# A change to a kernel

A Trainium2 kernel in raw Bass. Each change is traced through the code before it is run; then its result is given, and at the end why.

## The inputs

From the reference program:

~~~python
D_MODEL = 1024
BATCH = 1
SEQ = 512
DEPTH = 1
HEAD_DIM = 64
NSA_HEADS = D_MODEL // (2 * HEAD_DIM)
NSA_KV_GROUPS = max(1, NSA_HEADS // 4)
NSA_HPG = NSA_HEADS // NSA_KV_GROUPS
NSA_CMP_LEN = 32
NSA_CMP_STRIDE = 16
NSA_CMP_HID = 128
NSA_SEL_BLOCK = 64
NSA_SEL_TOP = 16
NSA_WINDOW = 512
NSA_Q_CHUNK = 64
MOBA_HEADS = D_MODEL // (2 * HEAD_DIM)
MOBA_BLOCK = 256
MOBA_TOP = 3
MOBA_Q_CHUNK = 32
N_EXPERTS = 32
TOP_K = 4
D_FF = 1024
SWIGLU_LIMIT = 7.0
SWIGLU_ALPHA = 1.702
MOE_BLOCK = 128
EPS = 1e-6
NEG = -1e30
FORCE_SCORE = 1e4
NSA_W = NSA_HEADS * HEAD_DIM
NSA_KV_W = NSA_KV_GROUPS * HEAD_DIM
MOBA_W = MOBA_HEADS * HEAD_DIM
MIX_W = NSA_W + MOBA_W
IN_WIDTHS = (NSA_W, NSA_KV_W, NSA_KV_W, NSA_KV_W, NSA_KV_W, NSA_KV_W, NSA_KV_W,
             3 * NSA_HEADS, MOBA_W, MOBA_W, MOBA_W)
IN_W = sum(IN_WIDTHS)
_gather_blocks = jax.vmap(jax.vmap(lambda blocks, idx: blocks[idx]))
CONV_C = 1024
CONV_W = 31
FOX_HEADS = 16
FOX_HD = 64
Q_BLOCK = 128
def setup_inputs(seed=0):
    out = dict(first_inputs(seed))
    for name, value in second_inputs(seed + 1).items():
        if name != "x":
            out[name + "_2"] = value
    return out
def setup_inputs(seed=0):
    import zlib
    import numpy as np
    out = dict(_drawn_inputs(seed))
    spreads = {}
    factors = {'ln1_g': 7.255,
     'ln2_g': 2.974,
     'nsa_q_gain': 8.0,
     'nsa_k_gain': 8.0,
     'moba_q_gain': 8.0,
     'moba_k_gain': 8.0,
     'router_b': 3.07,
     'exp_b1': 7.301,
     'exp_b2': 34.404,
     'norm1_g_2': 3.031,
     'conv_ln_g_2': 19.917,
     'conv_ln_b_2': 21.136,
     'normf_g_2': 8.233,
     'conv_b_2': 8.0,
     'norm2_g_2': 7.295}
    for name, (base, spread) in spreads.items():
        noise = np.random.default_rng([zlib.crc32(name.encode()), seed]).standard_normal(out[name].shape)
        drawn = base * np.exp(spread * noise) if base else spread * noise
        out[name] = jnp.asarray(drawn.astype(out[name].dtype))
    for name, factor in factors.items():
        out[name] = (out[name] * factor).astype(out[name].dtype)
    return out
~~~

## The kernel

This version passes the check below. Parts that the changes do not touch are left out, as marked.

~~~python
import math
from contextlib import ExitStack
import concourse.bass as bass
from concourse import mybir
F32 = mybir.dt.float32
F32R = mybir.dt.float32r
BF16 = mybir.dt.bfloat16
U32 = mybir.dt.uint32
I32 = mybir.dt.int32
ALU = mybir.AluOpType
ACT = mybir.ActivationFunctionType
AX = mybir.AxisListType.X
P = 128
D = 1024
S = 512
NT = S // P
KC = D // P
HD = 64
AUG = HD + 2
EPS = 1e-6
NEG = -1e30
W = 512
# ... lines 23 to 29 left out
N_EXP, TOP_K, FF = 32, 4, 1024
MAX_BLOCKS = (S * TOP_K + N_EXP * (P - 1)) // P
CONV_W = 31
FOX_HEADS = 16
PEER_HEADS, PEER_TOPK, PEER_KEYS = 8, 16, 128
# ... lines 35 to 65 left out
    at, cols = 0, []
# ... lines 67 to 74 left out
        self.eng, self.sem, self.n, self.base = eng, sem, 0, 0
# ... lines 76 to 90 left out
class Env:
    def __init__(self, nc, ctx, d):
# ... lines 93 to 99 left out
        self.w_used = ctx.enter_context(nc.semaphore("w_used"))
        self.a_used = ctx.enter_context(nc.semaphore("a_used"))
        self.users, self.of_pe, self.of_dve = [], [], []
        self.used = self.used_dve = 0
    def const(self, name, rows=P):
        at, n = CONST_COLS[name]
        return self.consts[0:rows, at:at + n]
# ... lines 107 to 109 left out
    def load(self, sp, w, c0, cols, by_dve=False):
# ... lines 111 to 117 left out
        own, sem = (self.of_dve, self.a_used) if by_dve else (self.of_pe, self.w_used)
# ... lines 119 to 123 left out
    def arrived(self, pe):
# ... lines 125 to 129 left out
def stage(nc, name, held=()):
    ctx = ExitStack()
    sb = lambda n, shape, dt=F32: ctx.enter_context(nc.sbuf_tensor(f"{name}_{n}", shape, dt))
    ps = lambda n, shape, dt=F32: ctx.enter_context(nc.psum_tensor(f"{name}_{n}", shape, dt))
    sems = list(held)
    def sem(n):
        sems.append(nc.alloc_semaphore(f"{name}_{n}"))
        return sems[-1]
# ... lines 138 to 144 left out
class Pieces:
    def __init__(self, env, name, ctx):
        nc, at = env.nc, env.ring_at
        self.env = env
# ... lines 149 to 152 left out
        self.hi_done, self.lo_done, self.used, self.summed = (nc.alloc_semaphore(f"{name}_{n}") for n in ("hi_done", "lo_done", "used", "summed"))
# ... lines 154 to 161 left out
    def load(self, sp, w, half, c0, cols=W, by_dve=False):
# ... lines 163 to 170 left out
        own, sem = (self.of_dve, self.summed) if by_dve else (self.of_pe, self.used)
        own.append((i, parts, cols))
        self.users.append((sem, len(own)))
    def load_tile(self, sp, w, c0, cols=W, by_dve=False):
        for half in range(2):
# ... lines 176 to 178 left out
    def round(self, act):
        m = self.rounds
        self.rounds += 1
        i, parts, cols = self.of_pe[m]
# ... lines 183 to 186 left out
        self.env.nc.scalar.activation(self.hi[:, m % RAW, 0:n], self.raw[:, i % RAW, 0:n], ACT.Copy).then_inc(self.hi_done, 1)
# ... lines 188 to 190 left out
        i, parts, cols = self.of_pe[m]
# ... lines 192 to 196 left out
        i, parts, cols = self.of_pe[self.rounds]
# ... lines 198 to 208 left out
        i, parts, cols = self.of_pe[m]
# ... lines 210 to 220 left out
        i, parts, cols = self.of_pe[m]
# ... lines 222 to 224 left out
        i, parts, cols = self.of_dve[self.sums]
# ... lines 226 to 228 left out
def product(nc, out, lhs, rhs, start, stop):
    nc.tensor.matmul(out, lhs[0], rhs[0], start=start, stop=False)
    nc.tensor.matmul(out, lhs[0], rhs[1], start=False, stop=False)
    return nc.tensor.matmul(out, lhs[1], rhs[0], start=False, stop=stop)
def keep_busy(nc, env, bank, n):
    for i in range(n):
        nc.tensor.matmul(bank, env.const("ident"), env.consts[:, 0:W], start=True, stop=True)
# ... lines 236 to 242 stand in the diff
            if t in before:
                before[t]()
            if half == 0 and freed is not None:
                pe.wait_ge(freed, n_freed + t + 1)
            for k in range(4):
# ... lines 248 to 255 stand in the diff
                last.then_inc(self.done, 1)
            if after is not None:
# ... lines 258 to 266 stand in the diff
        else:
            eng.wait_ge(self.pieces.used, self.ends[j])
FRONT = (2, 0, 3, 1)
LATER = tuple(range(4, 12))
# ... lines 271 to 273 left out
def modulate_op(env, pieces, dve, step, mod, c_act, n, half, k, at):
    own = mod[:, ada_tile(LATER[n])]
    if k == 0:
        pieces.now = pieces.take_raw(dve)
# ... lines 278 to 283 left out
class Small:
    def __init__(self, nc, ctx):
        sb = lambda n, shape: ctx.enter_context(nc.sbuf_tensor(f"small_{n}", shape, F32))
# ... lines 287 to 296 left out
def first_norm(env, mod, c_act, ht, z, pieces, acc, small):
    nc, d = env.nc, env.d
    ctx, sb, ps, sem = stage(nc, "ada")
    ON_DVE, ON_PE = ((0, 1, 2), (4, 5, 6)), ((3,), (7,))
    B_SCALE, G_AT = KC, 2 * KC
    with ctx:
# ... lines 303 to 305 left out
        own = lambda n: mod[:, n * W:(n + 1) * W]
# ... lines 307 to 346 left out
        def _(act):
# ... lines 348 to 358 left out
            for t in range(2):
                nc.scalar.activation(normed(t), env.x[:, t, :], ACT.Copy, scale=rstd[:, t:t + 1]).then_inc(normed_act, 1)
            for n in range(2 * NT):
                q, t = n // NT, n % NT
                act.wait_ge(turn, n + 1)
                nc.scalar.activation(x_t[:, 4 * q:4 * q + 4, t * P:(t + 1) * P], turned[:, t, :].rearrange("p (k c) -> p k c", k=4), ACT.Copy).then_inc(moved, 1)
# ... lines 365 to 455 left out
                    last = nc.tensor.matmul(col_ps[:, n, 2, j:j + 1], own(n)[:, j * P:(j + 1) * P], env.const("ones")[:, 0:1], start=True, stop=True)
# ... lines 457 to 460 left out
                    nc.tensor.matmul(turned[:, 0, :], env.const("ident"), env.consts[:, 0:W], start=True, stop=True)
# ... lines 462 to 470 left out
                        last = nc.tensor.transpose(turned[:, t, i * P:(i + 1) * P], normed(t)[:, (4 * q + i) * P:(4 * q + i + 1) * P], env.const("ident"))
# ... lines 472 to 478 left out
            nc.tensor.transpose(gb_ps, gb_rows[:], env.const("ident")[0:3 * KC, 0:3 * KC]).then_inc(gb_turn, 1)
# ... lines 480 to 496 left out
def project_and_compress(env, mod, c_act, ht, z, kct, vc, gs, pieces, acc, small):
    nc, d = env.nc, env.d
    ctx, sb, ps, sem = stage(nc, "in1", small.semaphores)
    gains, pos, w2, landed, small_landed, a_landed = small.gains, small.pos, small.w2, small.landed, small.small_landed, small.a_landed
    PAIRS = CMP_LEN // 2
    with ctx:
# ... lines 503 to 519 left out
        cols = [min(W, IN1 - c) for c in range(0, IN1, W)]
        tiles = Tiles(nc, pieces, acc, done)
# ... lines 522 to 556 left out
                    last = nc.tensor.transpose(turned[:, n % 2, t * P:(t + 1) * P], twice[:, n, t].rearrange("p r e -> p (r e)"), env.const("ident"))
# ... lines 558 to 585 left out
                    last = nc.tensor.transpose(kps[0:AUG, g, :], kc[0:N_CMP, g, :], env.const("ident")[0:N_CMP, 0:N_CMP])
# ... lines 587 to 605 left out
        def _(act):
# ... lines 607 to 616 left out
            for q, j in enumerate(ORDER):
# ... lines 618 to 633 left out
                for i in of_tile(j):
                    act.wait_ge(summed, i + 1)
                    cut = ms[:, :, first_ms(i):first_ms(i) + parts[i][1]]
                    nc.scalar.activation(cut, cut, ACT.Sqrt, bias=eps[:], scale=1.0 / HD).then_inc(root, 1)
# ... lines 638 to 645 left out
        def _(dve):
            chain = Chain(dve, chain_s)
            def sum_half(i):
                n, half = i // 2, i % 2
                own = mod[:, ada_tile(LATER[n])]
# ... lines 651 to 657 left out
            def keep_high(n):
                dve.wait_ge(turn, n + 1)
                nc.vector.tensor_copy(kvt[high, n // GROUPS, n % GROUPS, 0:S - 1], turned[high, n % 2, 1:S]).then_inc(high_moved, 1)
# ... lines 661 to 708 left out
            for q, j in enumerate(ORDER):
# ... lines 710 to 715 left out
                if q == 0:
                    for n in range(2 * GROUPS):
                        c0 = (C_KC, C_VC)[n // GROUPS] + n % GROUPS * HD
                        nc.vector.tensor_copy(twice[:, n], z[:, :, c0:c0 + HD].unsqueeze(2).to_broadcast([P, NT, 2, HD])).then_inc(doubled, 1)
# ... lines 720 to 740 left out
                if q == 4:
                    dve.wait_ge(kturn, 1)
                    for g in range(GROUPS):
                        chain.also(nc.vector.tensor_copy(kct[0:AUG, g, :], kps[0:AUG, g, :]))
                    chain.wait()
class Head:
# ... lines 747 to 753 stand in the diff
    UNITS, STEPS = 2 * NT, 2 * NT * len(heads)
    with ctx:
        part = lambda a, n: env.spare[:, a * S:(a + n) * S].rearrange("p (u s) -> p u s", u=n)
        qt, kt, prob, probt = part(0, 4), part(4, 4), part(8, 2), part(10, 2)
        zeros = env.spare[:, 12 * S:12 * S + D]
        rows = sb("rows", [P, 4, NT, AUG])
        nmax = sb("nmax", [P, 2, NT]); rsum = sb("rsum", [P, 2, 2, NT]); wgt = sb("wgt", [P, 3, NT])
        o1 = sb("o1", [P, NT, HD]); o2 = sb("o2", [P, NT, HD])
        cs = sb("cs", [P, NT, N_CMP]); cmax = sb("cmax", [P, NT]); csum = sb("csum", [P, NT]); ct = sb("ct", [P, S])
# ... lines 763 to 771 stand in the diff
        for i, head in enumerate(heads):
            base.append(len(number))
            for what in head.operands:
                number[i, what] = len(number)
            versions.append((versions[-1] if versions else 0) + (1 if head.k else 0))
        n_cmp = lambda i: sum(1 for h in heads[:i] if h.cmp)
        q_place = lambda i, u: i % 2 * 2 + (u if len(heads[i].q) == 2 else 0)
        k_place = lambda i, u: versions[i] % 2 * 2 + u
        moves_before = lambda i: base[i] + len(heads[i].operands) + n_cmp(i - 1 if i else 0)
        turn_of = lambda i: base[i] + len(heads[i].operands) + n_cmp(i) + (len(heads[i + 1].operands) if i + 1 < len(heads) else 0)
        first_move = lambda i, m: m if i == 0 else base[i] + n_cmp(i - 1) + m
        step = lambda g: (g // UNITS, g % UNITS // 2, g % 2)
        turn_bank = lambda i, m: tq if i else (tq[:], pt[:, 0, :], pt[:, 1, :], cps[:])[m]
        @block.sync
# ... lines 786 to 791 stand in the diff
                sp.dma_start(fill.rearrange("(b p) n -> p b n", p=P), zeros.unsqueeze(1).to_broadcast([P, n, D])).then_inc(filled, 16)
# ... lines 793 to 798 stand in the diff
                for m, (kind, u) in enumerate(head.operands):
                    n = base[i] + m
# ... lines 801 to 803 left out
                    src, col, aug = (zq, head.q[u], head.aug_q[u]) if kind == "q" else (zk, head.k[u], head.aug_k[u])
                    nc.gpsimd.tensor_copy(rows[:, n % 4, :, 0:HD], src[:, :, col:col + HD]).then_inc(prep, 1)
                    nc.gpsimd.tensor_copy(rows[:, n % 4, :, HD:AUG], aug).then_inc(prep, 1)
        @block.tensor
        def _(pe):
            def operand(i, m):
                n = base[i] + m
                pe.wait_ge(prep, 2 * n + 2)
                if i:
                    pe.wait_ge(tq_moved, first_move(i, m))
                for t in range(NT):
                    last = nc.tensor.transpose(turn_bank(i, m)[0:AUG, t * P:(t + 1) * P], rows[:, n % 4, t, :], ident)
                last.then_inc(tq_turn, 1)
# ... lines 817 to 823 stand in the diff
            def turn(g):
                i, t, u = step(g)
                pe.wait_ge(exped, g + 1)
                for k in range(t + 1):
                    last = nc.tensor.transpose(pt[:, g % 2, k * P:(k + 1) * P], prob[:, g % 2, k * P:(k + 1) * P], ident)
# ... lines 829 to 846 left out
            def cmp_turn(i):
                pe.wait_ge(c_exp, n_cmp(i) + 1)
                pe.wait_ge(tq_moved, turn_of(i))
                for t in range(NT):
                    last = nc.tensor.transpose(tq[0:N_CMP, t * P:(t + 1) * P], cs[:, t, :], ident)
                last.then_inc(tq_turn, 1)
            def cmp_value(i):
                pe.wait_ge(tq_moved, turn_of(i) + 1)
                for t in range(NT):
# ... lines 856 to 863 stand in the diff
            score(1)
            for g in range(STEPS):
                i, n = g // UNITS, g % UNITS
                turn(g)
                if g + 2 < STEPS:
                    score(g + 2)
                if g:
# ... lines 871 to 877 stand in the diff
                if n == 6 and heads[i].cmp:
                    cmp_turn(i)
# ... lines 880 to 883 left out
        def _(act):
            def operand_out(i, m):
                act.wait_ge(tq_turn, first_move(i, m) + 1)
# ... lines 887 to 901 stand in the diff
                if n == 5 and heads[i].cmp:
                    act.wait_ge(c_sub, n_cmp(i) + 1)
                    nc.scalar.activation(cs[:], cs[:], ACT.Exp).then_inc(c_exp, 1)
                if n == 7 and heads[i].cmp:
                    act.wait_ge(tq_turn, turn_of(i) + 1)
                    nc.scalar.activation(ct[0:N_CMP, :], tq[0:N_CMP, :], ACT.Copy).then_inc(tq_moved, 1)
        @block.vector
        def _(dve):
            chain = Chain(dve, chain_s)
            bc = lambda a: a.unsqueeze(2).to_broadcast([P, NT, HD])
            def maximum(g):
                i, t, u = step(g)
                dve.wait_ge(scored, g + 1)
                nc.vector.tensor_reduce(nmax[:, u, t:t + 1], sc[:, g % 2, 0:(t + 1) * P], AX, ALU.max, negate=True).then_inc(maxed, 1)
            def move(g):
                i, t, u = step(g)
# ... lines 918 to 923 stand in the diff
                if n == (2 if head.cmp else 1):
                    dve.wait_ge(summed, (i + 1) * UNITS)
                    chain(nc.vector.reciprocal(r, r))
                if not head.cmp:
# ... lines 928 to 933 left out
                if n == 1:
                    dve.wait_ge(c_out, n_cmp(i) + 1)
# ... lines 936 to 951 left out
            nc.vector.tensor_copy(ident_b[:], ident).then_inc(masks, 1)
            nc.vector.tensor_copy(causal_b[:], env.const("causal")).then_inc(masks, 1)
# ... lines 954 to 972 left out
def nsa_and_moba(env, z, kct, vc, gs, y_dram, pieces, mod, c_act, step):
# ... lines 974 to 976 left out
    heads = []
# ... lines 978 to 982 left out
    for h in range(0, MOBA_HEADS, 2):
        pair = [h * HD, (h + 1) * HD]
        heads.append(Head([C_QM + c for c in pair], [C_VM + c for c in pair], [C_QM + c for c in pair], [cq[:, h], cq[:, h + 1]],
                          [C_KM + c for c in pair], [ck, ck]))
    sums = [g for g in range(33) if g >= 5 and g % 8 in (5, 6, 7, 0)]
    splits = [g for g in range(61, 86) if g % 8 in (4, 5, 6, 7, 0) and not 64 < g < 68]
    assert len(sums) == 16 and len(splits) == 16
    def loads(sp):
# ... lines 991 to 994 left out
    def act_between(act, g):
        if 44 <= g < 76 and g % 2 == 0:
            pieces.round_part(act, (g - 44) // 2 % 4)
    def dve_between(dve, g):
# ... lines 999 to 1004 left out
def first_mixer(env, mod, y_dram, blocks):
    nc = env.nc
    step = nc.alloc_semaphore("late_step")
    with nc.sbuf_tensor("gs", [P, NT, 24], F32) as gs, nc.sbuf_tensor("kct", [P, GROUPS, N_CMP], F32) as kct, \
            nc.sbuf_tensor("c_act", [P, KC], F32) as c_act, nc.sbuf_tensor("vc", [P, GROUPS, HD], F32) as vc:
        z_at = -(-nc.sbuf_base // 32) * 32
        with ExitStack() as C, nc.sbuf_tensor("z1", [P, NT, IN1], F32) as z:
# ... lines 1012 to 1014 left out
            with nc.sbuf_tensor("spare1", [P, 8192], F32) as env.spare:
                ht_lo = nc.alloc_sbuf_tensor_at("ht1_lo", [P, KC, S], F32R, offset=at + 4096 * 4)
                with nc.sbuf_tensor("ht1", [P, KC, S], F32R) as ht_hi, nc.psum_tensor("first_acc", [P, NT, W], F32) as acc:
# ... lines 1018 to 1040 left out
def output_and_route(env, z, zr, chunk_cols, ht_lo, pieces, mod, m, scratch_at):
    nc, d = env.nc, env.d
    ctx, sb, ps, sem = stage(nc, "out1")
# ... lines 1044 to 1046 left out
    with ctx:
# ... lines 1048 to 1054 left out
        laid = lambda n, shape, dt, at: nc.alloc_sbuf_tensor_at(f"out1_{n}", shape, dt, offset=scratch_at + at)
# ... lines 1056 to 1070 left out
        acc = ps("acc", [P, 4, W])
        tp2 = ps("tp2", [P, 2, W]); one_bank = [ps(f"bank{i}", [P, W]) for i in range(2)]
        lps, rps, cps = one_bank[0][:, 0:N_EXP], one_bank[1][:, 0:NT * N_EXP].rearrange("p (t e) -> p t e", t=NT), one_bank[1][:, NT * N_EXP:NT * N_EXP + N_EXP]
# ... lines 1074 to 1082 left out
        lifted, filled, first_ok, first_rows, compared, ordered, at_ok, at_done, numbered, x_turn, x_hi, row_names = (sem(n) for n in (
# ... lines 1084 to 1088 left out
        ident = env.const("ident")
        g1, shift, scale, g2 = mod[:, 2 * D:3 * D], mod[:, 3 * D:4 * D], mod[:, 4 * D:5 * D], m["g2"]
        sum_bank = [acc[:, 2, :], acc[:, 3, :]] + [one_bank[0][:], one_bank[1][:]] * 3
        sums = (0, 1, 4, 5, 2, 3, 6, 7)
# ... lines 1093 to 1117 left out
            nc.gpsimd.tensor_copy(ones_b[:], env.const("ones")).then_inc(copied, 1)
# ... lines 1119 to 1130 left out
                nc.tensor.matmul(sum_bank[i], env.const("ones"), mod[:, ada_tile(LATER[sums[i]])], start=True, stop=True).then_inc(mod_sum, 1)
# ... lines 1132 to 1136 left out
            def half(t, j, p):
                for kk in range(4 * p, 4 * p + 4):
                    chunk(t, j, kk)
# ... lines 1140 to 1279 left out
        def _(dve):
            chain = Chain(dve, chain_s)
            ALL = [P, N, N_EXP]
            def pick(t):
# ... lines 1284 to 1289 left out
                own = one[:, t * TOP_K:(t + 1) * TOP_K]
# ... lines 1291 to 1403 left out
            for t in range(NT):
                own = of_block[:, t * TOP_K:(t + 1) * TOP_K, 1]
# ... lines 1406 to 1426 left out
def expert_blocks(env, slots, expert_at, over_expert, n_over, row_pick, parts, h_dram, y_dram, landed, rows_at, col_ready, gathered, hi_done, lo_done, w_hi, w_lo, bend, first_x_lo, first_xt):
    nc, d = env.nc, env.d
    ctx, sb, ps, sem = stage(nc, "moe")
    SL = 8
    with ctx:
# ... lines 1432 to 1435 left out
        glu = sb("glu", [P, FF])
# ... lines 1437 to 1455 left out
        ident = env.const("ident")
# ... lines 1457 to 1459 left out
        order = [("x", n) for n in range(KC)] + [("y", n) for n in range(4)]
        at = lambda i, j: 8 + 12 * i + j
# ... lines 1462 to 1699 left out
        def _(act):
# ... lines 1701 to 1738 left out
            def rows_out(b, chunks):
                act.wait_ge(used, chunks)
                act.wait_ge(stored, b * 16 + 16)
                nc.scalar.activation(y[:], yp[:].rearrange("p q n -> p (q n)"), ACT.Copy).then_inc(y_moved, 1)
                act.wait_ge(y_moved, b + 2)
                act.dma_start(y_dram[span(b * P, P), :], y[:]).then_inc(stored, 16)
# ... lines 1745 to 1826 left out
                nc.vector.tensor_scalar(pick[u][0:96, 0:rows], env.const("ones", 96)[:, 0:rows], row_pick[0:96, span(b, 1)],
                                        None, ALU.mult).then_inc(pick_ready, 1)
# ... lines 1829 to 1940 left out
def combine_and_norm(env, one, gate, dest, y_dram, g_row, got_rows, ht, early, pieces, gain, first_loads):
    nc = env.nc
    ON_PE = TOP_K - 1
    ctx, sb, ps, sem = stage(nc, "norm3")
    with ctx:
# ... lines 1946 to 1973 left out
        def _(act):
            chain = Chain(act, act_s)
            for n in range(NT * ON_PE):
                nc.scalar.activation(diag[:, n, :], env.const("ident"), ACT.Copy, scale=gate[:, n // ON_PE, n % ON_PE:n % ON_PE + 1]).then_inc(diag_ok, 1)
                if n == 2 * ON_PE - 1:
                    act.wait_ge(mix_turn, 1)
                    nc.scalar.activation(mix_t, turned[0:N_EXP, 0, :].rearrange("e (t c) -> e t c", t=NT), ACT.Copy).then_inc(mix_ok, 1)
            act.wait_ge(eps_set, 1)
            chain(nc.scalar.activation(junk[:], eps[:], ACT.Sqrt))
            for t in range(NT):
# ... lines 1984 to 1988 left out
                for n in range(2 * t, 2 * t + 2):
                    act.wait_ge(turn, n + 1)
                    nc.scalar.activation(place(ht[0], n), bank(n), ACT.Copy).then_inc(hi_ok, 1)
        @block.vector
        def _(dve):
            chain = Chain(dve, chain_s)
            def rest(t):
                for n in range(2 * t, 2 * t + 2):
                    dve.wait_ge(hi_ok, n + 1)
                    nc.vector.tensor_tensor(place(ht[1], n), bank(n), place(ht[0], n).bitcast(F32), ALU.subtract).then_inc(lo_ok, 1)
# ... lines 1999 to 2021 left out
        def _(pe):
# ... lines 2023 to 2043 left out
                        last = nc.tensor.transpose(turned[:, n % 4, i * P:(i + 1) * P], h(t)[:, at:at + P], env.const("ident"))
# ... lines 2045 to 2048 left out
                last = nc.tensor.transpose(turned[0:N_EXP, 0, t * P:(t + 1) * P], mix[:, t, :], env.const("ident"))
# ... lines 2050 to 2054 left out
                sum_rows(t)
                turn_rows(t - 1)
            pe.wait_ge(added, NT - 1)
# ... lines 2058 to 2064 stand in the diff
    with ctx:
        taps = sb("taps", [P, KC, CONV_W]); cols = sb("cols", [P, 3, KC]); held = sb("held", [P, 2, NT, W])
# ... lines 2067 to 2073 stand in the diff
            "landed", "f_landed", "gate_done", "sig_done", "glu_done", "done", "freed", "tap", "chain", "wf_ok", "f_sum", "f_moved", "f_turn",
            "mins", "exped", "plus", "logged", "lsd", "summed", "conv_done", "msum", "centred", "squared", "vsum", "root", "normed", "eps_set", "sq_summed"))
        stored = [sem("stored_a"), sem("stored_b")]
        block = ctx.enter_context(nc.Block())
# ... lines 2078 to 2084 stand in the diff
        gate = lambda p, c: gat[:, c, :] if p % 2 == 0 else acc[:, 2 + c, :]
        @block.sync
        def _(sp):
            sp.dma_start(taps[:], d["conv_w"]).then_inc(landed, 16)
            sp.dma_start(cols[:], d["conv_cols"]).then_inc(landed, 16)
            sp.dma_start(wf[:], d["w_in2"].rearrange("(k p) n -> p k n", p=P)[:, :, C2_F:C2_F + H]).then_inc(f_landed, 16)
# ... lines 2091 to 2100 left out
        def _(pe):
            for p in range(KC // 2):
                if p >= 2:
                    pe.wait_ge(glu_done, 2 * p - 2)
                w = pieces.take(pe)
                for c in range(2):
                    for k in range(KC):
                        last = product(nc, value(p, c), tuple(a[:, k, c * P:(c + 1) * P] for a in w), tuple(a[:, k, :] for a in ht), k == 0, k == KC - 1)
                last.then_inc(pieces.used, 1)
                w = pieces.take(pe)
                for c in range(2):
                    for k in range(KC):
# ... lines 2113 to 2137 stand in the diff
            pe.wait_ge(conv_done, 1)
            nc.tensor.matmul(val[:, 0, :], env.const("ones"), total[:], start=True, stop=True).then_inc(msum, 1)
            tiles.multiply(pe, ht, freed, NT * 7)
            pe.wait_ge(sq_summed, 1)
            nc.tensor.matmul(val[:, 1, :], env.const("ones"), mean[:], start=True, stop=True).then_inc(vsum, 1)
            tiles.multiply(pe, ht, freed, NT * 8)
        @block.scalar
        def _(act):
            def rows_out(j, out, func, scale=1.0):
                for t in range(NT):
                    tiles.ready(act, j, t)
                    nc.scalar.activation(out(t), acc[:, t, :], func, scale=scale).then_inc(freed, 1)
# ... lines 2150 to 2152 left out
            def held_gate(j, u):
# ... lines 2154 to 2158 left out
                act.dma_start(sg_dram[side].rearrange("(t p) n -> p t n", p=P)[:, :, half * W:(half + 1) * W], held[:, u]).then_inc(stored[u], 16)
            next_pieces(2)
            for p in range(KC // 2):
                for c in range(2):
                    n = 2 * p + c
                    if n >= 2:
                        act.wait_ge(glu_done, n - 1)
                    if c == 0:
                        act.wait_ge(gate_done, p + 1)
                    else:
# ... lines 2169 to 2187 stand in the diff
                next_pieces(2)
            for u in range(2):
                act.wait_ge(stored[u], 32)
            for c in range(KC):
                act.wait_ge(centred, c + 1)
                nc.scalar.activation(sq[:, c, :], conv[:, c, :], ACT.Square).then_inc(squared, 1)
# ... lines 2194 to 2203 left out
        def _(dve):
            chain = Chain(dve, chain_s)
            taken = [0]
            def glu_of(n):
                dve.wait_ge(sig_done, n + 1)
                nc.vector.tensor_tensor(glu[:, n, PAD:PAD + S], value(n // 2, n % 2), sig[:, n % 2, :], ALU.mult).then_inc(glu_done, 1)
            def convolve(count):
                for i in range(taken[0], min(taken[0] + count, CONV_W * KC)):
                    pair, tap, u = i // (2 * CONV_W), i % (2 * CONV_W) // 2, i % 2
                    n = 2 * pair + u
                    if tap == 0:
                        dve.wait_ge(glu_done, n + 1)
                        ins = nc.vector.tensor_scalar(conv[:, n, :], glu[:, n, 0:S], taps[:, n, 0:1], cols[:, 0, n:n + 1], ALU.mult, ALU.add)
                    else:
                        dve.wait_ge(tap_s, i - 1)
                        ins = nc.vector.scalar_tensor_tensor(conv[:, n, :], glu[:, n, tap:tap + S], taps[:, n, tap:tap + 1], conv[:, n, :], ALU.mult, ALU.add)
                    ins.then_inc(tap_s, 1)
# ... lines 2221 to 2228 stand in the diff
            nc.vector.tensor_tensor(wf_lo[:], wf[:], wf_hi[:].bitcast(F32), ALU.subtract).then_inc(wf_ok, 1)
            dve.wait_ge(landed, 32)
            for c in range(3):
# ... lines 2232 to 2234 left out
            for c in range(RAW, 26):
# ... lines 2236 to 2254 left out
                if c == 17:
                    dve.wait_ge(logged, 1)
                    chain(nc.vector.tensor_scalar(f[:], f[:], 0.0, None, ALU.min))
                    chain(nc.vector.tensor_tensor(ls[:], f[:], ls[:], ALU.subtract))
# ... lines 2259 to 2267 stand in the diff
            dve.wait_ge(msum, 1)
            chain(nc.vector.tensor_scalar(mean[:], val[:, 0, :], 1.0 / D, None, ALU.mult))
            for c in range(KC):
                nc.vector.tensor_tensor(conv[:, c, :], conv[:, c, :], mean[:], ALU.subtract).then_inc(centred, 1)
# ... lines 2272 to 2278 left out
            for c in range(KC):
                nc.vector.tensor_tensor(conv[:, c, :], conv[:, c, :], rstd[:], ALU.mult).then_inc(normed, 1)
def second_mixer(env, m, y_dram, routed):
    nc, d = env.nc, env.d
    C = ExitStack()
    with C:
        sb = lambda n, shape, dt=F32: C.enter_context(nc.sbuf_tensor(n, shape, dt))
        pieces = Pieces(env, "mix2", None)
        at = -(-nc.sbuf_base // 32) * 32
        room = sb("room", [P, 5 * KC * S + KC * (S + PAD)])
        piece = KC * S
# ... lines 2290 to 2301 stand in the diff
                pieces.load(sp, d["w_in2"], None, C2_GATE + p * 2 * P, 2 * P)
        def later_loads(sp):
            for j in range(2):
# ... lines 2305 to 2315 stand in the diff
                pieces.round_part(act, (g - 8) // 2 % 4)
# ... lines 2317 to 2324 stand in the diff
    def __getitem__(self, key):
        _, k, cols = key
# ... lines 2327 to 2329 left out
def join_and_peer(env, pieces, o, conv, conv_hi, conv_lo, sga, sg_dram, at):
    nc, d = env.nc, env.d
    ctx, sb, ps, sem = stage(nc, "last", pieces.semaphores)
    K, SL, GR = PEER_TOPK, 8, 2
    UNITS = NT * PEER_HEADS
# ... lines 2335 to 2338 left out
    with ctx:
# ... lines 2340 to 2350 left out
        def small(n, shape, dt=F32):
# ... lines 2352 to 2354 left out
        ht = small("ht", [P, KC, P]); qt = small("qt", [P, 2, 2, P]); sc = small("sc", [P, 2, 2, PEER_KEYS]); cand = small("cand", [P, K * K])
# ... lines 2356 to 2374 left out
        acc, tp = banks[:, 0:NT, :], banks[:, NT:8, :]
        sums = lambda t: banks[:, 2 * (t % 2):2 * (t % 2) + 2, :]
# ... lines 2377 to 2380 left out
        landed, done, freed, conv_ok, cut_ok, row_turn, hi_ok, lo_ok, mixed = (sem(f"join_{n}") for n in (
            "landed", "done", "freed", "conv_ok", "cut_ok", "turn", "hi_ok", "lo_ok", "mixed"))
# ... lines 2383 to 2391 left out
        ident = env.const("ident")
        tiles = Tiles(nc, pieces, acc, done)
# ... lines 2394 to 2398 left out
        def _(sp):
            sp.dma_start(sga[:], sg_dram[0].rearrange("(t p) n -> p t n", p=P)).then_inc(landed, 16)
            sp.dma_start(sgb[:], sg_dram[1].rearrange("(t p) n -> p t n", p=P)).then_inc(landed, 16)
# ... lines 2402 to 2443 left out
        def _(pe):
            def turn_rows(src, n):
                k = n % KC
# ... lines 2447 to 2453 stand in the diff
                for q in range(2):
                    for i in range(4):
                        last = nc.tensor.transpose(turned[:, q, i * P:(i + 1) * P], h(t)[:, (4 * q + i) * P:(4 * q + i + 1) * P], ident)
                    last.then_inc(turn, 1)
            def query(u, side):
                t, head = u // PEER_HEADS, u % PEER_HEADS
                if side == 0:
# ... lines 2461 to 2463 left out
                    if t == 0 and head % 2 == 0:
                        pe.wait_ge(wq_landed[head // 2], 32)
# ... lines 2466 to 2470 left out
            def score(u):
# ... lines 2472 to 2476 left out
                last.then_inc(scored, 1)
            for n in range(4):
                turn_rows(o, n)
            conv_arrived = lambda kk: pe.wait_ge(cut_ok, kk + 1)
# ... lines 2481 to 2493 left out
            def mix(j, half, t, ks):
                for k in ks:
                    kk = 4 * half + k
# ... lines 2497 to 2540 left out
            for u in range(UNITS):
                t, head = u // PEER_HEADS, u % PEER_HEADS
# ... lines 2543 to 2577 left out
        def _(act):
            chain = Chain(act, act_s)
            def rows_out(first):
                for n in range(first, first + 4):
                    act.wait_ge(row_turn, n + 1)
                    nc.scalar.activation(ht3[0].rows(n % KC), tp[:, n % 4, :].rearrange("p (t c) -> p t c", t=NT), ACT.Copy).then_inc(hi_ok, 1)
# ... lines 2584 to 2631 left out
            for u in range(UNITS):
                t, head = u // PEER_HEADS, u % PEER_HEADS
# ... lines 2634 to 2683 left out
        def _(dve):
# ... lines 2685 to 2808 left out
            for u in range(UNITS):
                t, head = u // PEER_HEADS, u % PEER_HEADS
# ... lines 2811 to 2852 left out
def build(nc, d):
    with ExitStack() as ctx:
        env = Env(nc, ctx, d)
# ... lines 2856 to 2858 left out
        mod = held.enter_context(nc.sbuf_tensor("mod", [P, 6 * D], F32))
        moe, _, _, sem = stage(nc, "blocks")
        def blocks():
            sb = lambda n, shape, dt=F32: moe.enter_context(nc.sbuf_tensor(n, shape, dt, side="right"))
# ... lines 2863 to 2917 left out
~~~

## The check

Each version is built for the chip and then run in the instruction-level simulator with its race detector on. The run must end, and the outputs must be finite and agree with the reference within bounds. A version can fail by a data race, a semaphore race, a deadlock, NaN or inf, wrong values, a read of memory that it has not written, or a refusal by the build. The simulator fills memory that was never written with NaN and refuses most reads of bytes that still belong to an earlier tile.

## Change 1, to the kernel above

~~~diff
--- before.py
+++ after.py
@@ -236,7 +236,7 @@
 class Tiles:
     def __init__(self, nc, pieces, acc, done):
         self.nc, self.pieces, self.acc, self.done, self.ends = nc, pieces, acc, done, []
-    def half(self, pe, ht, half, freed=None, n_freed=0, after=None, order=range(NT), before={}, arrived=None):
+    def half(self, pe, ht, half, freed=None, n_freed=0, after=None, order=range(NT), before={}, arrived=None, by_channel=False):
         w = self.pieces.take(pe)
         cols = w[0].shape[2]
         for t in order:
@@ -248,8 +248,11 @@
                 kk = 4 * half + k
                 if arrived is not None and t == order[0]:
                     arrived(kk)
-                last = product(self.nc, self.acc[:, t, 0:cols], tuple(a[:, kk, t * P:(t + 1) * P] for a in ht), tuple(a[:, k, :] for a in w),
-                               kk == 0, kk == KC - 1)
+                if by_channel:
+                    lhs, rhs = tuple(a[:, k, t * P:(t + 1) * P] for a in w), tuple(a[:, kk, :] for a in ht)
+                else:
+                    lhs, rhs = tuple(a[:, kk, t * P:(t + 1) * P] for a in ht), tuple(a[:, k, :] for a in w)
+                last = product(self.nc, self.acc[:, t, 0:rhs[0].shape[1]], lhs, rhs, kk == 0, kk == KC - 1)
             if t == NT - 1:
                 last.then_inc(self.pieces.used, 1)
             elif half == 1:
@@ -258,9 +261,9 @@
                 after(t)
         if half == 1:
             self.ends.append(self.pieces.takes)
-    def multiply(self, pe, ht, freed=None, n_freed=0):
-        self.half(pe, ht, 0, freed, n_freed)
-        self.half(pe, ht, 1)
+    def multiply(self, pe, ht, freed=None, n_freed=0, by_channel=False):
+        self.half(pe, ht, 0, freed, n_freed, by_channel=by_channel)
+        self.half(pe, ht, 1, by_channel=by_channel)
     def ready(self, eng, j, t):
         if t < NT - 1:
             eng.wait_ge(self.done, (NT - 1) * j + t + 1)
@@ -747,7 +750,7 @@
     def __init__(self, q, v, out, aug_q, k=None, aug_k=None, gate=None, cmp=None):
         self.q, self.v, self.out, self.aug_q, self.k, self.aug_k, self.gate, self.cmp = q, v, out, aug_q, k, aug_k, gate, cmp
         self.operands = [("q", u) for u in range(len(q))] + [("k", u) for u in range(2 if k else 0)]
-def attention(env, name, zs, heads, fill=None, loads=None, act_between=None, dve_between=None):
+def attention(env, name, zs, heads, fill=None, loads=None, act_between=None, dve_between=None, by_channel=False):
     nc = env.nc
     ctx, sb, ps, sem = stage(nc, name)
     zq, zk, zv = zs
@@ -763,9 +766,9 @@
         ident_b = sb("ident_b", [P, P], BF16); causal_b = sb("causal_b", [P, P], BF16)
         tq = ps("tq", [P, S]); sc = ps("sc", [P, 2, S]); pt = ps("pt", [P, 2, S]); o = ps("o", [P, 2, 2, NT, HD]); cps = ps("cps", [P, 512])
         (prep, tq_turn, tq_moved, scored, maxed, exped, turned, moved, summed, o_free, c_free, chain_s, c_scored, c_sub, c_exp, c_out, masks,
-         zero_set, filled) = (sem(n) for n in (
+         zero_set, filled, ones_set, brought) = (sem(n) for n in (
             "prep", "tq_turn", "tq_moved", "scored", "maxed", "exped", "turned", "moved", "summed", "o_free", "c_free", "chain", "c_scored", "c_sub",
-            "c_exp", "c_out", "masks", "zero_set", "filled"))
+            "c_exp", "c_out", "masks", "zero_set", "filled", "ones_set", "brought"))
         block = ctx.enter_context(nc.Block())
         ident = env.const("ident")
         number, versions, base = {}, [], []
@@ -786,6 +789,19 @@
         def _(sp):
             if loads is not None:
                 loads(sp)
+            if by_channel:
+                for i, head in enumerate(heads):
+                    if i >= 2:
+                        sp.wait_ge(scored, UNITS * (i - 1))
+                    for u in range(2):
+                        own = slice(u * HD, (u + 1) * HD)
+                        sp.dma_start(qt[0:HD, q_place(i, u), :], zq[own, i, :]).then_inc(brought, 16)
+                        sp.dma_start(kt[0:HD, k_place(i, u), :], zk[own, i, :]).then_inc(brought, 16)
+                    if i == 0:
+                        sp.wait_ge(ones_set, 2)
+                    for u in range(2):
+                        sp.dma_start(qt[HD:HD + 1, q_place(i, u), :], head.aug_q[u]).then_inc(brought, 16)
+                        sp.dma_start(kt[HD + 1:AUG, k_place(i, u), :], head.aug_k[u]).then_inc(brought, 16)
             if fill is not None:
                 sp.wait_ge(zero_set, 1)
                 n = fill.shape[0] // P
@@ -793,6 +809,10 @@
                 sp.wait_ge(filled, 16)
         @block.gpsimd
         def _(pool):
+            if by_channel:
+                nc.gpsimd.memset(qt[HD:AUG], -1.0).then_inc(ones_set, 1)
+                nc.gpsimd.memset(kt[HD:AUG], 1.0).then_inc(ones_set, 1)
+                return
             for i, head in enumerate(heads):
                 if i == 1 and fill is not None:
                     nc.gpsimd.memset(zeros, 0.0).then_inc(zero_set, 1)
@@ -817,7 +837,10 @@
             def score(g):
                 i, t, u = step(g)
                 if t == 0:
-                    pe.wait_ge(tq_moved, moves_before(i))
+                    if by_channel:
+                        pe.wait_ge(brought, 8 * 16 * (i + 1))
+                    else:
+                        pe.wait_ge(tq_moved, moves_before(i))
                 end = (t + 1) * P
                 nc.tensor.matmul(sc[:, g % 2, 0:end], qt[0:AUG, q_place(i, u), t * P:end], kt[0:AUG, k_place(i, u), 0:end], start=True, stop=False)
                 nc.tensor.matmul(sc[:, g % 2, t * P:end], ident_b[:], causal_b[:], start=False, stop=True).then_inc(scored, 1)
@@ -856,8 +879,9 @@
                     last = nc.tensor.matmul(cps[:, 256 + t * HD:256 + (t + 1) * HD], ct[0:N_CMP, t * P:(t + 1) * P], heads[i].cmp[1][0:N_CMP, :],
                                             start=True, stop=True)
                 last.then_inc(c_out, 1)
-            for m in range(len(heads[0].operands)):
-                operand(0, m)
+            if not by_channel:
+                for m in range(len(heads[0].operands)):
+                    operand(0, m)
             keep_busy(nc, env, sc[:, 0, :], 1)
             pe.wait_ge(masks, 2)
             score(0)
@@ -871,7 +895,7 @@
                     value(g - 1)
                 if n == 0 and i and heads[i - 1].cmp:
                     cmp_value(i - 1)
-                if i + 1 < len(heads) and 1 <= n <= len(heads[i + 1].operands):
+                if not by_channel and i + 1 < len(heads) and 1 <= n <= len(heads[i + 1].operands):
                     operand(i + 1, n - 1)
                 if n == 3 and heads[i].cmp:
                     cmp_score(i)
@@ -887,15 +911,16 @@
                 kind, u = heads[i].operands[m]
                 dst = qt[0:AUG, q_place(i, u)] if kind == "q" else kt[0:AUG, k_place(i, u)]
                 nc.scalar.activation(dst, turn_bank(i, m)[0:AUG, :], ACT.Copy).then_inc(tq_moved, 1)
-            for m in range(len(heads[0].operands)):
-                operand_out(0, m)
+            if not by_channel:
+                for m in range(len(heads[0].operands)):
+                    operand_out(0, m)
             for g in range(STEPS):
                 i, t, u = step(g)
                 n = g % UNITS
                 act.wait_ge(maxed, g + 1)
                 nc.scalar.activation(prob[:, g % 2, 0:(t + 1) * P], sc[:, g % 2, 0:(t + 1) * P], ACT.Exp, bias=nmax[:, u, t:t + 1],
                                      accum_out=rsum[:, i % 2, u, t:t + 1]).then_inc(exped, 1)
-                if i + 1 < len(heads) and 2 <= n <= len(heads[i + 1].operands) + 1:
+                if not by_channel and i + 1 < len(heads) and 2 <= n <= len(heads[i + 1].operands) + 1:
                     operand_out(i + 1, n - 2)
                 if act_between is not None:
                     act_between(act, g)
@@ -918,6 +943,8 @@
                 dve.wait_ge(turned, g + 1)
                 nc.vector.tensor_copy(probt[:, g % 2, 0:(t + 1) * P], pt[:, g % 2, 0:(t + 1) * P]).then_inc(moved, 1)
             def result(i, u):
+                if by_channel:
+                    return zq[:, i, :].rearrange("p (t n) -> p t n", t=NT)[:, :, u * HD:(u + 1) * HD]
                 return zq[:, :, heads[i].out[u]:heads[i].out[u] + HD]
             def finish(i, n):
                 head, r, own = heads[i], rsum[:, i % 2], o[:, i % 2]
@@ -2058,7 +2085,7 @@
             keep_busy(nc, env, sums[:, NT % 2, 0, :], 7)
             turn_rows(NT - 1)
             keep_busy(nc, env, sums[:, NT % 2, 0, :], 2)
-def conv_and_qkv(env, pieces, ht, zq, zk, zv, conv, glu, sg_dram, aug_q, aug_k, later_loads):
+def conv_and_qkv(env, pieces, ht, zq, zk, zv, conv, glu, sg_dram, sums, later_loads):
     nc, d = env.nc, env.d
     ctx, sb, ps, sem = stage(nc, "conv")
     H = FOX_HEADS
@@ -2067,7 +2094,7 @@
         mean = sb("mean", [P, S]); rstd = sb("rstd", [P, S]); eps = sb("eps", [P, 1])
         total = rstd
         wf = sb("wf", [P, KC, H]); wf_hi = sb("wf_hi", [P, KC, H], F32R); wf_lo = sb("wf_lo", [P, KC, H], F32R); bf = sb("bf", [P, H])
-        ft = sb("ft", [H, S]); f = sb("f", [P, NT, H]); neg = sb("neg", [P, NT, H]); ls = sb("ls", [P, NT, H])
+        ft = sums; f = sb("f", [P, NT, H]); neg = sb("neg", [P, NT, H]); ls = sb("ls", [P, NT, H])
         val = ps("val", [P, 2, S]); gat = ps("gat", [P, 2, S]); acc = ps("acc", [P, NT, W])
         (landed, f_landed, gate_done, sig_done, glu_done, done, freed, tap_s, chain_s, wf_ok, f_sum, f_moved, f_turn, mins, exped, plus, logged,
          lsd, summed, conv_done, msum, centred, squared, vsum, root, normed, eps_set, sq_summed) = (sem(n) for n in (
@@ -2078,7 +2105,7 @@
         sig = held[:, 0, 0:2, :]
         sq = held[:].rearrange("p a t n -> p (a t) n")
         fps = gat[:, 0, 0:NT * H].rearrange("p (t h) -> p t h", t=NT)
-        cps = gat[:, 1, 0:NT * H].rearrange("p (t h) -> p t h", t=NT)
+        cps = gat[0:H, 1, :]
         tiles = Tiles(nc, pieces, acc, done)
         begin = pieces.takes
         value = lambda p, c: (val if p % 2 == 0 else acc)[:, c, :]
@@ -2113,25 +2140,25 @@
                         last = product(nc, gate(p, c), tuple(a[:, k, c * P:(c + 1) * P] for a in w), tuple(a[:, k, :] for a in ht), k == 0, k == KC - 1)
                     last.then_inc(gate_done if c == 0 else pieces.used, 1)
             pe.wait_ge(glu_done, KC - 1)
-            tiles.half(pe, ht, 0, order=(0, 2, 1, 3), before={1: lambda: pe.wait_ge(glu_done, KC)})
-            tiles.half(pe, ht, 1)
+            tiles.half(pe, ht, 0, order=(0, 2, 1, 3), before={1: lambda: pe.wait_ge(glu_done, KC)}, by_channel=True)
+            tiles.half(pe, ht, 1, by_channel=True)
             pe.wait_ge(wf_ok, 2)
             for k in range(KC):
                 last = product(nc, val[0:H, 0, :], (wf_hi[:, k, :], wf_lo[:, k, :]), tuple(a[:, k, :] for a in ht), k == 0, k == KC - 1)
             last.then_inc(f_sum, 1)
-            tiles.multiply(pe, ht, freed, 0)
+            tiles.multiply(pe, ht, freed, 0, by_channel=True)
             pe.wait_ge(f_moved, 1)
             for t in range(NT):
                 last = nc.tensor.transpose(fps[:, t, :], ft[:, t * P:(t + 1) * P], env.const("ident")[0:H, 0:H])
             last.then_inc(f_turn, 1)
             for j in range(2, 6):
-                tiles.multiply(pe, ht, freed, NT * (j - 1))
+                tiles.multiply(pe, ht, freed, NT * (j - 1), by_channel=j < 4)
                 if j == 4:
                     pe.wait_ge(lsd, 1)
                     for t in range(NT):
                         for s in range(t):
-                            nc.tensor.matmul(cps[:, t, :], env.const("ones"), ls[:, s, :], start=(s == 0), stop=False)
-                        last = nc.tensor.matmul(cps[:, t, :], env.const("cum_incl"), ls[:, t, :], start=(t == 0), stop=True)
+                            nc.tensor.matmul(cps[:, t * P:(t + 1) * P], ls[:, s, :], env.const("ones"), start=(s == 0), stop=False)
+                        last = nc.tensor.matmul(cps[:, t * P:(t + 1) * P], ls[:, t, :], env.const("cum_incl"), start=(t == 0), stop=True)
                     last.then_inc(summed, 1)
             for j in range(6, 8):
                 tiles.multiply(pe, ht, freed, NT * (j - 1))
@@ -2169,19 +2196,19 @@
                         act.wait_ge(pieces.used, begin + 2 * p + 2)
                     nc.scalar.activation(sig[:, c, :], gate(p, c), ACT.Sigmoid).then_inc(sig_done, 1)
                 next_pieces(2)
-            rows_out(0, lambda t: zq[:, t, 0:W], ACT.Copy, HD ** -0.5)
+            rows_out(0, lambda c: zq[:, c, :], ACT.Copy, HD ** -0.5)
             next_pieces(2)
             act.wait_ge(f_sum, 1)
             nc.scalar.copy(ft[:], val[0:H, 0, :]).then_inc(f_moved, 1)
-            rows_out(1, lambda t: zq[:, t, W:D], ACT.Copy, HD ** -0.5)
+            rows_out(1, lambda c: zq[:, 4 + c, :], ACT.Copy, HD ** -0.5)
             next_pieces(2)
-            rows_out(2, lambda t: zk[:, t, 0:W], ACT.Copy)
+            rows_out(2, lambda c: zk[:, c, :], ACT.Copy)
             next_pieces(2)
             act.wait_ge(mins, 1)
             nc.scalar.activation(ls[:], neg[:], ACT.Exp).then_inc(exped, 1)
             act.wait_ge(plus, 1)
             nc.scalar.activation(ls[:], ls[:], ACT.Ln).then_inc(logged, 1)
-            rows_out(3, lambda t: zk[:, t, W:D], ACT.Copy)
+            rows_out(3, lambda c: zk[:, 4 + c, :], ACT.Copy)
             next_pieces(2)
             for j in range(4, 8):
                 held_gate(j, j % 2)
@@ -2221,8 +2248,6 @@
                 taken[0] = min(taken[0] + count, CONV_W * KC)
             nc.vector.memset(eps[:], EPS).then_inc(eps_set, 1)
             chain(nc.vector.memset(glu[:, :, 0:PAD], 0.0))
-            chain(nc.vector.memset(aug_q[:], 1.0))
-            chain(nc.vector.memset(aug_k[:], 1.0))
             dve.wait_ge(f_landed, 32)
             nc.vector.tensor_copy(wf_hi[:], wf[:]).then_inc(wf_ok, 1)
             dve.wait_ge(wf_ok, 1)
@@ -2259,9 +2284,7 @@
                     dve.sem_inc(lsd, 1)
                 if c == 22:
                     dve.wait_ge(summed, 1)
-                    by_head = cps.rearrange("p t h -> p h t")
-                    chain(nc.vector.tensor_copy(aug_q[:, :, :, 0], by_head))
-                    chain(nc.vector.tensor_scalar(aug_k[:, :, :, 1], by_head, -1.0, None, ALU.mult))
+                    chain(nc.vector.tensor_copy(sums[:], cps))
                 if c == 23:
                     dve.wait_ge(tap_s, CONV_W * KC)
                     nc.vector.tensor_reduce(total[:], conv[:].rearrange("p c s -> p s c"), AX, ALU.add).then_inc(conv_done, 1)
@@ -2290,12 +2313,12 @@
         laid = lambda n, i, shape, dt=F32: nc.alloc_sbuf_tensor_at(n, shape, dt, offset=at + i * piece * 4)
         ht = laid("ht3_hi", 0, [P, KC, S], F32R), laid("ht3_lo", 1, [P, KC, S], F32R)
         early = laid("ht3_early_hi", 0, [P, KC, S]), laid("ht3_early_lo", 1, [P, KC, S])
-        zq, zk, conv = laid("zq", 2, [P, NT, D]), laid("zk", 3, [P, NT, D]), laid("conv_rows", 4, [P, KC, S])
+        zq, zk, conv = laid("zq", 2, [P, KC, S]), laid("zk", 3, [P, KC, S]), laid("conv_rows", 4, [P, KC, S])
         zv, glu = laid("zv", 5, [P, NT, D]), laid("glu", 5, [P, KC, S + PAD])
         conv_hi, conv_lo = laid("conv_hi", 3, [P, KC, S], F32R), laid("conv_lo", 4, [P, KC, S], F32R)
         got_rows, sga, env.spare = laid("got_rows", 2, [P, NT * TOP_K, D]), laid("sga", 5, [P, NT, D]), laid("spare2", 0, [P, 2 * piece])
         sg_dram = [nc.dram_tensor(f"gate_rows{i}", (S, D), F32, kind="Internal").ap() for i in range(2)]
-        aug_q = sb("fox_q", [P, FOX_HEADS, NT, 2]); aug_k = sb("fox_k", [P, FOX_HEADS, NT, 2])
+        sums = sb("fox_sums", [FOX_HEADS, S])
         def first_loads(sp):
             for p in range(2):
                 pieces.load(sp, d["w_in2"], None, p * 2 * P, 2 * P)
@@ -2305,11 +2328,11 @@
                 pieces.load_tile(sp, d["w_conv_out"], j * W)
         combine_and_norm(env, m["one"], m["gate"], m["dest"], y_dram, m["g2"][:], got_rows, ht, early, pieces, d["norm1_g"], first_loads)
         routed.close()
-        conv_and_qkv(env, pieces, ht, zq, zk, zv, conv, glu, sg_dram, aug_q, aug_k, later_loads)
+        conv_and_qkv(env, pieces, ht, zq, zk, zv, conv, glu, sg_dram, sums, later_loads)
         heads = []
         for h in range(0, FOX_HEADS, 2):
             pair = [h * HD, (h + 1) * HD]
-            heads.append(Head(pair, pair, pair, [aug_q[:, h], aug_q[:, h + 1]], pair, [aug_k[:, h], aug_k[:, h + 1]]))
+            heads.append(Head(pair, pair, pair, [sums[h:h + 1, :], sums[h + 1:h + 2, :]], pair, [sums[h:h + 1, :], sums[h + 1:h + 2, :]]))
         first_split = [g for g in range(16, 48) if g % 8 >= 4]
         def act_between(act, g):
             if 8 <= g < 40 and g % 2 == 0:
@@ -2317,8 +2340,9 @@
         def dve_between(dve, g):
             if g in first_split:
                 pieces.split_part(dve, g % 4)
-        attention(env, "att2", (zq, zk, zv), heads, act_between=act_between, dve_between=dve_between)
-        join_and_peer(env, pieces, zq, conv, conv_hi, conv_lo, sga, sg_dram, at)
+        attention(env, "att2", (zq, zk, zv), heads, act_between=act_between, dve_between=dve_between, by_channel=True)
+        o = zq[:].rearrange("p c (t n) -> p t c n", t=NT)
+        join_and_peer(env, pieces, o, conv, conv_hi, conv_lo, sga, sg_dram, at)
 class ByTile:
     def __init__(self, both, i):
         self.both, self.i = both, i
@@ -2447,7 +2471,8 @@
                 if n >= 4:
                     pe.wait_ge(lo_ok, n - 3)
                 for t in range(NT):
-                    last = nc.tensor.transpose(tp[:, n % 4, t * P:(t + 1) * P], src[:, t, k * P:(k + 1) * P], ident)
+                    rows_in = src[:, t, k, :] if src is o else src[:, t, k * P:(k + 1) * P]
+                    last = nc.tensor.transpose(tp[:, n % 4, t * P:(t + 1) * P], rows_in, ident)
                 last.then_inc(row_turn, 1)
             def turn_tile(t):
                 pe.wait_ge(ready, t + 1)
~~~

### Trace

**Step 1. Hunks in order.**
- `Tiles.half`: new `by_channel` swaps lhs and rhs and writes `acc[:, t, 0:rhs[0].shape[1]]`.
- `multiply` passes the flag through.
- `attention`: new flag, plus semaphores `ones_set` and `brought`.
- SP block: 8 DMAs per head pair into `qt` and `kt`, each `brought` +16. Reuse waits on `scored`; `ones_set` is waited on once.
- Pool block: two memsets of rows 64:66, then a return.
- PE `score`: waits on `brought` at `8 * 16 * (i + 1)` in place of `tq_moved`.
- PE and ACT: operand transposes and their copies are skipped.
- DVE `result`: writes into `zq[:, i, :]`.
- `conv_and_qkv`: `ft = sums`, and `cps = gat[0:H, 1, :]`. Tiles 0 to 3 go by channel, the prefix-sum operands are swapped, `rows_out` destinations change, the aug memsets go, and `cps` is copied to `sums`.
- `second_mixer`: `zq` and `zk` become `[P, KC, S]`; `sums` is `[16, S]`; heads take rows of `sums`; a rearranged `o` is passed on.
- `turn_rows`: four-index read when `src is o`.

**Step 2. By-channel product.** For t=0, k=0, lhs is `w[:, 0, 0:128]` and rhs is `ht[:, 0, :]`, 512 wide. The output is 128 channels by 512 tokens, 2 KiB, one bank. For t=3 the channels are 384:512. Contraction is still the model dimension over kk 0..7, with start at 0 and stop at 7. Are all three terms of the hi/lo split kept? `product` uses lhs[0]·rhs[0], lhs[0]·rhs[1] and lhs[1]·rhs[0], which is symmetric under the swap. Tile j=0 fills `zq[:, 0..3]` and j=1 fills `zq[:, 4 + c, :]`. Tiles 2 and 3 fill `zk` the same way, and `by_channel=j < 4` covers exactly those two within `range(2, 6)`. Done and used increments are unchanged.

**Step 3. Prefix sums.** The old output was `[token, head]`, with cum_incl as lhs. The new one has lhs `ls[:, s, :]` (128x16) and rhs ones or cum_incl (128x128), so out[h, n] = Σ ls[k, h]·cum[k, n]. That is the transpose of the old result, on 16 partitions. Each t region opens with start=True only after the previous region is finished. Per the Trainium skill's PSUM page, such a start clears the bank's bits and not its data, so finished columns survive. Total width is 4·128·4 B = 2 KiB, one bank.

**Step 4. `sums` doing duty as `ft`.** ACT writes `ft` from `val[0:H, 0, :]` after `f_sum`. PE transposes it after `f_moved`. DVE overwrites it at c == 22 after `summed`. Can that overwrite catch the transposes? PE issues them before the prefix-sum matmuls that raise `summed`, and matmuls complete in program order, so the reads are over. The DVE copy reads fp32 PSUM and writes SBUF with matching `[16, 512]` shapes, which is legal. The old aug buffers took 1024 B per partition and are gone; `sums` replaces the same-width `ft`, so space does not grow.

**Step 5. Values in qt and kt.** Pair i=0, u=1 reads `zq[64:128, 0, :]` into `qt[0:64, 1, :]`, the channels of head 1. Pair 7 reads `zq[:, 7, :]`, heads 14 and 15. Row 64 of qt is cum and row 65 is -1. Row 64 of kt is 1 and row 65 is cum. The dot product adds cum_q − cum_k, as the old aug columns did. The memsets start at partition 64 and cover all four slots. DMA to single partitions 64 and 65 starting there is an SBUF access through dim 0. `ones_set` at 2 is reached before the first aug DMA and holds for all later ones on the SP queue.

**Step 6. Slot reuse.** Pair 2 writes q slots 0 and 1 after `scored` >= 8, meaning all eight score steps of pair 0. Pair 7 waits for 48, pairs 0 to 5. K places alternate too, as `versions` rises by one for each head: 1, 2, 3. `scored` is raised by the last matmul reading those slots, so the write-after-read is closed.

**Step 7. The `brought` count.** Each pair issues 8 DMAs of 16, and PE waits for 128 at pair 0 and 256 at pair 1. Is anything between pair 0's DMAs and pair 1's? The only reuse wait is `if i >= 2: sp.wait_ge(scored, UNITS * (i - 1))`. For i=0 and i=1 SP issues 16 DMAs, with just the `ones_set` wait inside pair 0, before its aug loads. No wait for pair 0 to land exists before pair 1 is issued. Then PE's `wait_ge(brought, 128)` has 256 possible increments in flight. Example: seven DMAs of pair 0 complete (112) and one of pair 1 completes (16). The count is 128 while one aug row of pair 0 has not landed.

**Step 8. Could queue order close it?** All these DMAs are issued from SP. The Trainium skill's page on DMA says completion is not FIFO per issuing engine, and that two in-flight DMAs sharing a semaphore can satisfy the earlier one's wait with the later one's increments. Shapes sharpen this: `[64, 512]` copies and one-row copies need not use the same engines in the same shares. The queue closes nothing.

**Step 9. Middle and last pairs.** Pair 3 is issued after `scored` >= 16, so pairs 0 and 1 have been scored, but pair 2 may still be landing. PE's wait for pair 2 is 384, which pair 3's increments can help reach. At pair 7 the wait is 1024 of 1024, so only the last is exact. The ambiguity recurs for i = 0 to 6. Separate names elsewhere (`landed` beside `f_landed`, `stored_a` and `stored_b`, indexed `wq_landed`) show other DMA streams split by semaphore.

**Step 10. Result writes and later readers.** `result` puts token p of tile t, dimension d at `zq[p, i, t*128 + u*64 + d]`. The rearrange `p c (t n) -> p t c n` gives `o[:, t, k, :]`, the 128 columns of pair k. `turn_rows` indexes exactly that. Does the DVE write hit `zq[:, i, :]` before its DMA has read it? The path goes through PE's wait at 128·(i+1), which carries the weakness of step 7. Apart from that count it is ordered.

**Step 11. Deadlock.** SP for pair 2 needs 8 scores, which need pair 0 and no operand turn. `tq_turn` and `tq_moved` have no remaining waiters in this mode, since no pair has `cmp`. `zero_set` is unused because `fill` is None. No cycle forms.

**Step 12. Weighing.** Layouts, sums, slots and space are consistent. The one fault is `brought`: a wait at an intermediate value that increments from two unordered groups of DMAs can meet. It is structural on every schedule, from the first score onward. The unordered operand reads are its consequence, so the forecast is a semaphore race reported at PE's wait for 128. A pass is left only if the detector treats one queue's completions as ordered.

Verdict before the run: it fails with a semaphore race (chance of passing: 22 in 100).

### Result

The version failed with a semaphore race.

~~~text
SemaphoreRace: PE (I-11064) waits for semaphore $135 att2_brought >= 128, which can be met by SP (I-10984) (incremented it to 16), SP (I-10985) (incremented it to 32), SP (I-10986) (incremented it to 48), SP (I-10987) (incremented it to 64), SP (I-10989) (incremented it to 80), SP (I-10990) (incremented it to 96), SP (I-10991) (incremented it to 112), SP (I-10992) (incremented it to 128) and also by SP (I-10987) (incremented it to 64), SP (I-10989) (incremented it to 80), SP (I-10990) (incremented it to 96), SP (I-10991) (incremented it to 112), SP (I-10992) (incremented it to 128), SP (I-10993) (incremented it to 144), SP (I-10994) (incremented it to 160), SP (I-10995) (incremented it to 176): on hardware the wait may pass after either.
~~~

## Trying a fix

Step 7 found this fault: PE's wait for `att2_brought >= 128` can pass on the first eight SP increments, I-10984 to I-10992, or on the set that omits I-10984 to I-10986 and takes I-10993 to I-10995 of the next pair instead. Only adjacent pairs overlap, so two alternating semaphores suffice.

~~~diff
--- before.py
+++ after.py
@@ -767,7 +767,8 @@
         tq = ps("tq", [P, S]); sc = ps("sc", [P, 2, S]); pt = ps("pt", [P, 2, S]); o = ps("o", [P, 2, 2, NT, HD]); cps = ps("cps", [P, 512])
         (prep, tq_turn, tq_moved, scored, maxed, exped, turned, moved, summed, o_free, c_free, chain_s, c_scored, c_sub, c_exp, c_out, masks,
-         zero_set, filled, ones_set, brought) = (sem(n) for n in (
+         zero_set, filled, ones_set) = (sem(n) for n in (
             "prep", "tq_turn", "tq_moved", "scored", "maxed", "exped", "turned", "moved", "summed", "o_free", "c_free", "chain", "c_scored", "c_sub",
-            "c_exp", "c_out", "masks", "zero_set", "filled", "ones_set", "brought"))
+            "c_exp", "c_out", "masks", "zero_set", "filled", "ones_set"))
+        brought = [sem("brought_a"), sem("brought_b")]
         block = ctx.enter_context(nc.Block())
         ident = env.const("ident")
@@ -796,11 +797,11 @@
                     for u in range(2):
                         own = slice(u * HD, (u + 1) * HD)
-                        sp.dma_start(qt[0:HD, q_place(i, u), :], zq[own, i, :]).then_inc(brought, 16)
-                        sp.dma_start(kt[0:HD, k_place(i, u), :], zk[own, i, :]).then_inc(brought, 16)
+                        sp.dma_start(qt[0:HD, q_place(i, u), :], zq[own, i, :]).then_inc(brought[i % 2], 16)
+                        sp.dma_start(kt[0:HD, k_place(i, u), :], zk[own, i, :]).then_inc(brought[i % 2], 16)
                     if i == 0:
                         sp.wait_ge(ones_set, 2)
                     for u in range(2):
-                        sp.dma_start(qt[HD:HD + 1, q_place(i, u), :], head.aug_q[u]).then_inc(brought, 16)
-                        sp.dma_start(kt[HD + 1:AUG, k_place(i, u), :], head.aug_k[u]).then_inc(brought, 16)
+                        sp.dma_start(qt[HD:HD + 1, q_place(i, u), :], head.aug_q[u]).then_inc(brought[i % 2], 16)
+                        sp.dma_start(kt[HD + 1:AUG, k_place(i, u), :], head.aug_k[u]).then_inc(brought[i % 2], 16)
             if fill is not None:
                 sp.wait_ge(zero_set, 1)
@@ -839,5 +840,5 @@
                 if t == 0:
                     if by_channel:
-                        pe.wait_ge(brought, 8 * 16 * (i + 1))
+                        pe.wait_ge(brought[i % 2], 8 * 16 * (i // 2 + 1))
                     else:
                         pe.wait_ge(tq_moved, moves_before(i))
~~~

Each semaphore now has one pair in flight. Pair i + 2 is issued only after `scored` reaches `UNITS * (i + 1)`, which follows PE's wait for pair i, so its increments come after that wait. Each semaphore ends at 512 for four pairs. The cost is one more semaphore per attention stage. The main risk is a fault in the layouts or in left-out readers that the first message hid; the traced values and slots look consistent, so a pass is likely. Chance of passing: 86 in 100.

The patched version passed the check.

The run confirms that with two alternating semaphores no later pair's increments can meet a wait of PE, and that no second fault shows in the simulator; the patched version was not run on a chip. The patch cures the fault and adds no wait: SP still issues one pair ahead, and all of the change is kept. It costs one semaphore more. No other printed place needs the same mend.

## Why change 1 failed

The deciding rule is the Trainium skill's page on DMA: completion is not FIFO per issuing engine, and DMAs in flight on one semaphore can fill each other's counts. Before the change PE waited on `tq_moved`, which ACT alone raised, one copy after another in program order. A chip would be harmed too: PE could multiply operands of pair 0 that have not landed (not run).

The trace in hindsight. The forecast was right. Step 7 decided it, with step 8 removing queue order as a defence; its seven-plus-one example is another member of the class that the message reports. Step 9 holds too.

Step 4 has a false claim, "space does not grow". The old aug buffers held 1024 B per partition through attention, and `ft` lived only in the conv stage. `sums` holds 2048 B throughout, so `combine_and_norm` and `attention`, which follow its allocation, grow by 1024 B, while the conv stage shrinks by 1024 B. The patched version keeps this and passed, so it did no harm.

Step 6 misplaces the increment: `scored` is raised by the mask matmul of `ident_b` and `causal_b`, which does not read `qt` or `kt`. The matmul that reads them is issued just before it and matmuls complete in program order, so the conclusion of step 6 stands. The pass also settles the layout, prefix-sum and slot-reuse doubts of steps 2 to 6 and 10 for the simulator.

To carry over. When DMA loads issued a group ahead replace engine copies and count on one semaphore, check whether the next group can be in flight when a wait asks for the current group's total. A reuse wait that covers only the group two back leaves two groups in flight to fill one count.
